# On-chip expansion of the sliding-window mask and bf16 identity from a compact fp32 input, with the matching attention start-up synchronisation

A Trainium2 kernel in raw Bass, reviewed for correctness before it was run.

## The reference

~~~python
import math
import jax, jax.numpy as jnp
from jax import lax
import numpy as np
D_MODEL = 1024
BATCH = 1
SEQ = 1024
DEPTH = 1
DEC_BATCH = 1
DEC_SEQ = 512
PAST_LEN = 128
D_FF = 2816
N_HEADS_A = 8
N_KV_A = 2
HEAD_DIM_A = 64
GROUP_A = N_HEADS_A // N_KV_A
WINDOW = 128
BLOCK = 128
N_HEADS_B = 8
Q_LORA = 256
KV_LORA = 128
NOPE_B = 64
ROPE_B = 32
QK_DIM_B = NOPE_B + ROPE_B
V_DIM_B = 64
ROPE_THETA = 10000.0
EPS = 1e-6
A_Q = N_HEADS_A * HEAD_DIM_A
A_KV = N_KV_A * HEAD_DIM_A
IN_WIDTH = A_Q + 2 * A_KV + Q_LORA + KV_LORA + ROPE_B
MIX_WIDTH = N_HEADS_A * HEAD_DIM_A + N_HEADS_B * V_DIM_B
N_MOD = 9
kernel_name = "hymba_swa_mla_macaron_adaln_encoder"
def rmsnorm(x, g):
    xf = x.astype(jnp.float32)
    y = xf * lax.rsqrt(jnp.mean(xf * xf, axis=-1, keepdims=True) + EPS)
    return (y * g.astype(jnp.float32)).astype(x.dtype)
def modulate(h, shift, scale):
    return h * (1 + scale[:, None, :]) + shift[:, None, :]
def rope(x):
    S, d = x.shape[1], x.shape[-1]
    pos = jnp.arange(S, dtype=jnp.float32)
    inv = ROPE_THETA ** (-jnp.arange(0, d, 2, dtype=jnp.float32) / d)
    ang = pos[:, None] * inv[None, :]
    cos = jnp.cos(ang)[None, :, None, :]
    sin = jnp.sin(ang)[None, :, None, :]
    xf = x.astype(jnp.float32)
    x1, x2 = xf[..., : d // 2], xf[..., d // 2:]
    out = jnp.concatenate([x1 * cos - x2 * sin, x2 * cos + x1 * sin], axis=-1)
    return out.astype(x.dtype)
def swiglu(h, wg, wu, wd):
    return (jax.nn.silu(h @ wg) * (h @ wu)) @ wd
def window_attention(q, k, v, sink):
    B, S, H, d = q.shape
    nb = S // BLOCK
    qb = q.reshape(B, nb, BLOCK, N_KV_A, GROUP_A, d)
    pad = ((0, 0), (BLOCK, BLOCK), (0, 0), (0, 0))
    kp = jnp.pad(k, pad).reshape(B, nb + 2, BLOCK, N_KV_A, d)
    vp = jnp.pad(v, pad).reshape(B, nb + 2, BLOCK, N_KV_A, d)
    kw = jnp.concatenate([kp[:, :-2], kp[:, 1:-1], kp[:, 2:]], axis=2)
    vw = jnp.concatenate([vp[:, :-2], vp[:, 1:-1], vp[:, 2:]], axis=2)
    s = jnp.einsum('bnqhgd,bnjhd->bnhgqj', qb, kw).astype(jnp.float32) / math.sqrt(d)
    qi = jnp.arange(BLOCK)[:, None]
    kj = jnp.arange(3 * BLOCK)[None, :]
    band = jnp.abs(kj - BLOCK - qi) <= WINDOW
    kpos = jnp.arange(nb)[:, None] * BLOCK + jnp.arange(3 * BLOCK)[None, :] - BLOCK
    inside = (kpos >= 0) & (kpos < S)
    mask = band[None, :, :] & inside[:, None, :]
    s = jnp.where(mask[None, :, None, None, :, :], s, -1e30)
    sk = sink.astype(jnp.float32).reshape(N_KV_A, GROUP_A)[None, None, :, :, None, None]
    m = jnp.maximum(jnp.max(s, axis=-1, keepdims=True), sk)
    p = jnp.exp(s - m)
    p = p / (jnp.sum(p, axis=-1, keepdims=True) + jnp.exp(sk - m))
    o = jnp.einsum('bnhgqj,bnjhd->bnqhgd', p.astype(v.dtype), vw)
    return o.reshape(B, S, H * d)
def dense_attention(q, k, v):
    B, S, H, dq = q.shape
    nb = S // BLOCK
    qb = q.reshape(B, nb, BLOCK, H, dq).transpose(1, 0, 2, 3, 4)
    scale = 1.0 / math.sqrt(dq)
    def one(qblk):
        s = jnp.einsum('bqhd,bkhd->bhqk', qblk, k).astype(jnp.float32) * scale
        p = jax.nn.softmax(s, axis=-1)
        return jnp.einsum('bhqk,bkhd->bqhd', p.astype(v.dtype), v)
    o = lax.map(one, qb)
    return o.transpose(1, 0, 2, 3, 4).reshape(B, S, H * v.shape[-1])
def token_mixing(h, w_in, swa_q_norm, swa_k_norm, swa_sink, mla_q_lora_norm, mla_w_uq,
                 mla_kv_lora_norm, mla_w_ukv, mla_q_norm, mla_k_norm, w_out):
    B, S, _ = h.shape
    z = h @ w_in
    cuts = np.cumsum([A_Q, A_KV, A_KV, Q_LORA, KV_LORA]).tolist()
    qa, ka, va, cq, ckv, kr = jnp.split(z, cuts, axis=-1)
    qa = rope(rmsnorm(qa.reshape(B, S, N_HEADS_A, HEAD_DIM_A), swa_q_norm))
    ka = rope(rmsnorm(ka.reshape(B, S, N_KV_A, HEAD_DIM_A), swa_k_norm))
    va = va.reshape(B, S, N_KV_A, HEAD_DIM_A)
    oa = window_attention(qa, ka, va, swa_sink)
    qb = (rmsnorm(cq, mla_q_lora_norm) @ mla_w_uq).reshape(B, S, N_HEADS_B, QK_DIM_B)
    kv = (rmsnorm(ckv, mla_kv_lora_norm) @ mla_w_ukv).reshape(B, S, N_HEADS_B, NOPE_B + V_DIM_B)
    k_nope, vb = kv[..., :NOPE_B], kv[..., NOPE_B:]
    k_rope = jnp.broadcast_to(kr[:, :, None, :], (B, S, N_HEADS_B, ROPE_B))
    kb = jnp.concatenate([k_nope, k_rope], axis=-1)
    qb = rmsnorm(qb, mla_q_norm)
    kb = rmsnorm(kb, mla_k_norm)
    qb = jnp.concatenate([qb[..., :NOPE_B], rope(qb[..., NOPE_B:])], axis=-1)
    kb = jnp.concatenate([kb[..., :NOPE_B], rope(kb[..., NOPE_B:])], axis=-1)
    ob = dense_attention(qb, kb, vb)
    return jnp.concatenate([oa, ob], axis=-1) @ w_out
def setup_inputs(seed: int = 0) -> dict:
    key = jax.random.key(seed)
    ks = jax.random.split(key, 32)
    f32 = jnp.float32
    def nrm(k, shape, std):
        return jax.random.normal(k, shape, f32) * std
    def gain(k, dim):
        return 1.0 + 0.02 * jax.random.normal(k, (DEPTH, dim), f32)
    L = DEPTH
    return {
        "x_prompt": nrm(ks[0], (BATCH, SEQ, D_MODEL), 1.0),
        "x_sample": nrm(ks[1], (DEC_BATCH, DEC_SEQ, D_MODEL), 1.0),
        "c_prompt": nrm(ks[2], (BATCH, D_MODEL), 1.0),
        "c_sample": nrm(ks[3], (DEC_BATCH, D_MODEL), 1.0),
        "ada_w": nrm(ks[4], (L, D_MODEL, N_MOD * D_MODEL), D_MODEL ** -0.5),
        "ada_b": nrm(ks[5], (L, N_MOD * D_MODEL), 0.02),
        "ffn1_norm": gain(ks[6], D_MODEL),
        "ffn1_wg": nrm(ks[7], (L, D_MODEL, D_FF), D_MODEL ** -0.5),
        "ffn1_wu": nrm(ks[8], (L, D_MODEL, D_FF), D_MODEL ** -0.5),
        "ffn1_wd": nrm(ks[9], (L, D_FF, D_MODEL), D_FF ** -0.5),
        "mix_norm": gain(ks[10], D_MODEL),
        "w_in": nrm(ks[11], (L, D_MODEL, IN_WIDTH), D_MODEL ** -0.5),
        "swa_q_norm": gain(ks[12], HEAD_DIM_A),
        "swa_k_norm": gain(ks[13], HEAD_DIM_A),
        "swa_sink": nrm(ks[14], (L, N_HEADS_A), 0.5),
        "mla_q_lora_norm": gain(ks[15], Q_LORA),
        "mla_w_uq": nrm(ks[16], (L, Q_LORA, N_HEADS_B * QK_DIM_B), Q_LORA ** -0.5),
        "mla_kv_lora_norm": gain(ks[17], KV_LORA),
        "mla_w_ukv": nrm(ks[18], (L, KV_LORA, N_HEADS_B * (NOPE_B + V_DIM_B)), KV_LORA ** -0.5),
        "mla_q_norm": gain(ks[19], QK_DIM_B),
        "mla_k_norm": gain(ks[20], QK_DIM_B),
        "w_out": nrm(ks[21], (L, MIX_WIDTH, D_MODEL), MIX_WIDTH ** -0.5),
        "ffn2_norm": gain(ks[22], D_MODEL),
        "ffn2_wg": nrm(ks[23], (L, D_MODEL, D_FF), D_MODEL ** -0.5),
        "ffn2_wu": nrm(ks[24], (L, D_MODEL, D_FF), D_MODEL ** -0.5),
        "ffn2_wd": nrm(ks[25], (L, D_FF, D_MODEL), D_FF ** -0.5),
        "final_norm": gain(ks[26], D_MODEL),
    }
def reference(x_prompt, x_sample, c_prompt, c_sample, ada_w, ada_b, ffn1_norm, ffn1_wg, ffn1_wu,
              ffn1_wd, mix_norm, w_in, swa_q_norm, swa_k_norm, swa_sink, mla_q_lora_norm, mla_w_uq,
              mla_kv_lora_norm, mla_w_ukv, mla_q_norm, mla_k_norm, w_out, ffn2_norm, ffn2_wg,
              ffn2_wu, ffn2_wd, final_norm):
    def trunk(x, c):
        for l in range(DEPTH):
            mod = jax.nn.silu(c) @ ada_w[l] + ada_b[l]
            sh1, sc1, g1, sh2, sc2, g2, sh3, sc3, g3 = jnp.split(mod, N_MOD, axis=-1)
            h = modulate(rmsnorm(x, ffn1_norm[l]), sh1, sc1)
            x = x + 0.5 * g1[:, None, :] * swiglu(h, ffn1_wg[l], ffn1_wu[l], ffn1_wd[l])
            h = modulate(rmsnorm(x, mix_norm[l]), sh2, sc2)
            y = token_mixing(h, w_in[l], swa_q_norm[l], swa_k_norm[l], swa_sink[l],
                             mla_q_lora_norm[l], mla_w_uq[l], mla_kv_lora_norm[l], mla_w_ukv[l],
                             mla_q_norm[l], mla_k_norm[l], w_out[l])
            x = x + g2[:, None, :] * y
            h = modulate(rmsnorm(x, ffn2_norm[l]), sh3, sc3)
            x = x + 0.5 * g3[:, None, :] * swiglu(h, ffn2_wg[l], ffn2_wu[l], ffn2_wd[l])
            x = rmsnorm(x, final_norm[l])
        return x
    y_prompt = trunk(x_prompt, c_prompt)
    y_sample = trunk(x_sample, c_sample)
    return (y_prompt, y_sample)
_drawn_inputs = setup_inputs
def setup_inputs(seed=0):
    import zlib
    import numpy as np
    out = dict(_drawn_inputs(seed))
    spreads = {}
    factors = {'ffn1_norm': 6.682,
     'mix_norm': 8.0,
     'swa_q_norm': 8.0,
     'swa_k_norm': 8.0,
     'swa_sink': 8.0,
     'mla_q_lora_norm': 8.0,
     'mla_kv_lora_norm': 8.0,
     'mla_q_norm': 8.0,
     'mla_k_norm': 8.0,
     'ffn2_norm': 7.522,
     'final_norm': 2.823}
    for name, (base, spread) in spreads.items():
        noise = np.random.default_rng([zlib.crc32(name.encode()), seed]).standard_normal(out[name].shape)
        drawn = base * np.exp(spread * noise) if base else spread * noise
        out[name] = __import__('jax').numpy.asarray(drawn.astype(out[name].dtype))
    for name, factor in factors.items():
        out[name] = (out[name] * factor).astype(out[name].dtype)
    return out
~~~

## The kernel before

This version passed the check below.

Parts that the change does not touch are left out, as marked.

~~~python
from contextlib import ExitStack
import concourse.bass as bass
import numpy as np
from concourse import mybir
F32 = mybir.dt.float32
F32R = mybir.dt.float32r
BF16 = mybir.dt.bfloat16
ALU = mybir.AluOpType
ACT = mybir.ActivationFunctionType
AX_X = mybir.AxisListType.X
P = 128
D = 1024
KD = D // P
S_PROMPT, S_SAMPLE = 1024, 512
TOK = S_PROMPT + S_SAMPLE
CH = 512
NCH = TOK // CH
NT = TOK // P
TPC = CH // P
F = 2816
FT = F // P
N_MOD = 9
NJ = N_MOD * KD
EPS = 1e-6
HA, KVA, DA = 8, 2, 64
HB, NOPE, ROPE, VB = 8, 64, 32, 64
QKB = NOPE + ROPE
QL, KVL = 256, 128
W_IN = HA * DA + 2 * KVA * DA + QL + KVL + ROPE
SH1, SC1, G1, SH2, SC2, G2, SH3, SC3, G3 = range(N_MOD)
ROW_G = NJ
ROW_QL = ROW_G + 3 * KD
ROW_KVL = ROW_QL + QL // P
ROW_QN = ROW_KVL + 1
ROW_KN = ROW_QN + 1
ROW_C = ROW_KN + 1
NROW = ROW_C + 2 * KD
def build(nc, io):
    with ExitStack() as ctx:
        def sem(name):
            return ctx.enter_context(nc.semaphore(name))
        def sb(scope, name, shape, dt=F32):
            return scope.enter_context(nc.sbuf_tensor(name, shape, dt))
        PS = ctx.enter_context(nc.psum_tensor("PS", [P, 8, 512], F32))
        ident = sb(ctx, "ident", [P, P])
        ones = sb(ctx, "ones", [P, P])
        eps_col = sb(ctx, "eps_col", [P, 3])
# ... lines 48 to 54 left out
        XT = sb(ctx, "XT", [P, KD, TOK])
        s0 = ExitStack()
        ADA_SLOTS = 6
# ... lines 58 to 61 left out
        H_lo = sb(sH, "H_lo", [P, KD, TOK], F32R)
        sW = ExitStack()
        W_hi = sb(sW, "W_hi", [P, 3, KD * P], F32R)
        W_lo = sb(sW, "W_lo", [P, 3, KD * P], F32R)
        raw = sb(sW, "raw", [P, 2, KD * P])
        tmp = sb(sW, "tmp", [P, 2, CH])
        s2 = ExitStack()
        rows = sb(s2, "rows", [P, P])
        silu_c = sb(s2, "silu_c", [P, 2, KD])
        x_in = sb(s2, "x_in", [P, 2, D])
        x_sq = sb(s2, "x_sq", [P, 2, CH])
        rstd = sb(s2, "rstd", [P, CH])
        xn = sb(s2, "xn", [P, 2, CH])
        s2.close()
        s3 = ExitStack()
        hid_hi = sb(s3, "hid_hi", [P, 2, TOK], F32R)
        hid_lo = sb(s3, "hid_lo", [P, 2, TOK], F32R)
        s3.close()
        s4 = ExitStack()
        x_out = sb(s4, "x_out", [P, 2, KD, P])
        y_sb = sb(s4, "y_sb", [P, 2, D])
        y_sq = sb(s4, "y_sq", [P, D])
        fgain = sb(s4, "fgain", [P, D])
        s4.close()
        sW.close()
        sA = ExitStack()
        mask = sb(sA, "mask", [P, NT, 2, P], BF16)
        ident16 = sb(sA, "ident16", [P, P], BF16)
        sink = sb(sA, "sink", [P, HA])
        sa = sb(sA, "sa", [P, 4, 16])
        kk = sb(sA, "kk", [P, 2, 2 * S_PROMPT])
        vv = sb(sA, "vv", [P, 2, S_PROMPT])
        qa = sb(sA, "qa", [P, 4, P])
        qb = sb(sA, "qb", [P, 2, 2, P])
        probs = sb(sA, "probs", [P, 2, S_PROMPT])
        pT = sb(sA, "pT", [P, 2, S_PROMPT])
        o_sb = sb(sA, "o_sb", [P, 2, P])
        sA.close()
        sH.close()
        sM = ExitStack()
        win_hi = sb(sM, "win_hi", [P, KD, W_IN], F32R)
        win_lo = sb(sM, "win_lo", [P, KD, W_IN], F32R)
        uq_hi = sb(sM, "uq_hi", [P, 2, HB * QKB], F32R)
        uq_lo = sb(sM, "uq_lo", [P, 2, HB * QKB], F32R)
        ukv_hi = sb(sM, "ukv_hi", [P, HB * (NOPE + VB)], F32R)
        ukv_lo = sb(sM, "ukv_lo", [P, HB * (NOPE + VB)], F32R)
        zeros = sb(sM, "zeros", [P, 2 * P])
        xs = sb(sM, "xs", [P, KD, P])
        rt = sb(sM, "rt", [P, P])
        hn = sb(sM, "hn", [P, KD, P])
        ht_hi = sb(sM, "ht_hi", [P, KD, P], F32R)
        ht_lo = sb(sM, "ht_lo", [P, KD, P], F32R)
        z_sb = sb(sM, "z_sb", [P, W_IN])
        z_sq = sb(sM, "z_sq", [P, 640 + QL + KVL + ROPE])
        st = sb(sM, "st", [P, 32])
# ... lines 117 to 139 left out
        scr_qa = nc.dram_tensor("scr_qa", (NT, P, 4 * P), F32, kind="Internal").ap()
        scr_ka = nc.dram_tensor("scr_ka", (NT + 2, P, 2 * P), F32, kind="Internal").ap()
        scr_va = nc.dram_tensor("scr_va", (NT + 2, P, KVA * DA), F32, kind="Internal").ap()
        scr_qb = nc.dram_tensor("scr_qb", (NT, QKB, HB, P), F32, kind="Internal").ap()
        scr_kb = nc.dram_tensor("scr_kb", (QKB, HB, TOK), F32, kind="Internal").ap()
        scr_vb = nc.dram_tensor("scr_vb", (NT, P, HB * VB), F32, kind="Internal").ap()
        w_in, w_uq, w_ukv = io["w_in"][0], io["mla_w_uq"][0], io["mla_w_ukv"][0]
        WH = W_IN // 2
        mix_pieces = [(w_in[k * P:(k + 1) * P, i * WH:(i + 1) * WH], WH,
# ... lines 149 to 152 left out
        N_MW = len(mix_pieces)
        Z_COLS = ((0, 512), (512, 768), (768, W_IN))
        row_plan = [(io["ada_b"].rearrange("a (r m) -> (a r) m", m=P), 0, NJ, P),
                    (io["ffn1_norm"].rearrange("a (r m) -> (a r) m", m=P), ROW_G, KD, P),
                    (io["mix_norm"].rearrange("a (r m) -> (a r) m", m=P), ROW_G + KD, KD, P),
                    (io["ffn2_norm"].rearrange("a (r m) -> (a r) m", m=P), ROW_G + 2 * KD, KD, P),
                    (io["mla_q_lora_norm"].rearrange("a (r m) -> (a r) m", m=P), ROW_QL, QL // P, P),
                    (io["mla_kv_lora_norm"], ROW_KVL, 1, P),
                    (io["mla_q_norm"][:, 0:NOPE], ROW_QN, 1, NOPE),
                    (io["mla_k_norm"][:, 0:NOPE], ROW_KN, 1, NOPE),
                    (io["c_prompt"].rearrange("a (r m) -> (a r) m", m=P), ROW_C, KD, P),
                    (io["c_sample"].rearrange("a (r m) -> (a r) m", m=P), ROW_C + KD, KD, P)]
        rows_landed = sem("rows_landed")
        consts_landed = sem("consts_landed")
# ... lines 167 to 223 left out
        vN = Steps("dve", "dve_norm", "rstd", "xr", "xrs", "h")
        vZ = Steps("dve", "dve_proj", "c_rstd", "ckv", "sums", "qk_rstd", "k_normed", "rot2", "rot1", "k_dup")
        vL = Steps("dve", "dve_latent", "cT_lo")
        vM = Steps("dve", "dve_mla", "q_sum", "rot2", "rot1", "q_rope", "q_rstd", "k_red", "k_sum", "k_rstd", "k_rope")
        vT = Steps("dve", "dve_mla_T", "kT")
        gN = Steps("pool", "pool_norm", "h_lo")
        gZ = Steps("pool", "pool_proj", "tables", "kr1", "kr2")
        gM = Steps("pool", "pool_mla", "table")
        pSc = Steps("pe", "scores_done", "scores")
        pPr = Steps("pe", "probs_turned", "pT")
        pOu = Steps("pe", "outputs_done", "out")
        pX = Steps("pe", "outputs_turned", "oT")
        aE = Steps("act", "exps_done", "exp")
        aP = Steps("act", "pT_copied_act", "pT")
        aX = Steps("act", "oT_hi_done", "o_hi")
        vB = Steps("dve", "bias_done", "bias")
        vR = Steps("dve", "recip_done", "recip")
        vP = Steps("dve", "pT_copied_dve", "pT")
        vO = Steps("dve", "outputs_scaled", "o")
        vX = Steps("dve", "oT_lo_done", "o_lo")
        swa_chain, mla_chain, den_chain = sem("swa_chain"), sem("mla_chain"), sem("den_chain")
        mw_landed = [sem(f"mw_landed{i}") for i in range(2)]
        mw_hi_ready, mw_ready = sem("mw_hi_ready"), sem("mw_ready")
        rope_landed, ropeb_landed, gains_landed = sem("rope_landed"), sem("ropeb_landed"), sem("gains_landed")
        zeros_ready, pads_written = sem("zeros_ready"), sem("pads_written")
        va_written, sw_written, vb_written = sem("va_written"), sem("sw_written"), sem("vb_written")
        mq_written, mk_written = sem("mq_written"), sem("mk_written")
        att_consts, k_landed, v_landed = sem("att_consts"), sem("k_landed"), sem("v_landed")
        window_k_landed = [sem(f"window_k_landed{i}") for i in range(2)]
        window_v_landed = [sem(f"window_v_landed{i}") for i in range(2)]
        qa_landed = [sem(f"qa_landed{i}") for i in range(4)]
        qb_landed = [sem(f"qb_landed{i}") for i in range(2)]
        wo_landed = [sem(f"wo_landed{i}") for i in range(2)]
        wo_hi, wo_ready, wo_done, wo_added = sem("wo_hi"), sem("wo_ready"), sem("wo_done"), sem("wo_added")
        x_staged, y_turned, y_scaled, y_summed = sem("x_staged"), sem("y_turned"), sem("y_scaled"), sem("y_summed")
        y_root, y_rstd, fgain_landed = sem("y_root"), sem("y_rstd"), sem("fgain_landed")
        y_written = [sem(f"y_written{i}") for i in range(2)]
        block = ctx.enter_context(nc.Block())
        RS, WS, DS = 2, 3, 2
        NPAIR = FT // 2
        UNITS = 6
        PER_FFN = NPAIR * UNITS
        STEPS = NCH * 4 + NCH * KD
        def gu_step(f, it, n, c):
            return it * STEPS + (f * NPAIR * STEPS + STEPS + n * NCH + c + 1)
        def down_step(f, it, i):
            return it * STEPS + (f * NPAIR * STEPS + STEPS + 4 * NCH + i + 1)
        def pair_start(f, it):
            return it * STEPS + (f * NPAIR * STEPS + STEPS)
        def ffn_loads(sp, f):
            wg, wu, wd = (io[f"ffn{f + 1}_{w}"][0] for w in ("wg", "wu", "wd"))
            wg = wg.rearrange("(k p) f -> p k f", p=P)
            wu = wu.rearrange("(k p) f -> p k f", p=P)
            with sp.Fori(0, NPAIR) as it:
                for n in range(UNITS):
                    sp.wait_ge(w_ready, it * UNITS + (f * PER_FFN + n + 1))
                    if n < 4:
                        src = (wg, wu)[n % 2][:, :, bass.ds((it * 2 + n // 2) * P, P)]
                        dst = raw[:, n % RS, :].rearrange("p (k m) -> p k m", k=KD)
                    else:
                        src = wd[bass.ds((it * 2 + n - 4) * P, P), :]
                        dst = raw[:, n % RS, :]
                    sp.dma_start(dst, src).then_inc(raw_landed[n % RS], 16)
        def ffn_split_hi(act, f, it, n):
            act.wait_ge(raw_landed[n % RS], (it * (UNITS // RS) + (f * PER_FFN + n - n % RS) // RS + 1) * 16)
            act.wait_ge(ffn_steps, pair_start(f, it - 1) + 4 * NCH if n == 0 else
                        pair_start(f, it) + (0, 0, 0, NCH, 2 * NCH, 3 * NCH)[n])
            act.activation(W_hi[:, n % WS, :], raw[:, n % RS, :], ACT.Copy).then_inc(w_hi_ready, 1)
        def ffn_split_lo(pool, f):
            base = f * PER_FFN
            with pool.Fori(0, NPAIR) as it:
                for n in range(UNITS):
                    pool.wait_ge(w_hi_ready, it * UNITS + (base + n + 1))
                    pool.tensor_tensor(W_lo[:, n % WS, :], raw[:, n % RS, :], W_hi[:, n % WS, :].bitcast(F32),
                                       ALU.subtract).then_inc(w_ready, 1)
        def three_pass(pe, out, w_hi, w_lo, m_hi, m_lo, first, last):
            pe.matmul(out, w_hi, m_hi, start=first, stop=False)
            pe.matmul(out, w_hi, m_lo, start=False, stop=False)
            return pe.matmul(out, w_lo, m_hi, start=False, stop=last)
        def ffn_pe(pe, f):
            with pe.Fori(0, NPAIR) as it:
# ... lines 305 to 414 left out
        ADA_G = NJ * P // CH
        ada_src = io["ada_w"][0].rearrange("(k p) n -> p k n", p=P)
        def start_loads(sp):
            sp.wait_ge(consts_set, 1)
            for src, r0, nr, w in row_plan:
                sp.dma_start(rows[r0:r0 + nr, 0:w], src).then_inc(rows_landed, 16)
            sp.dma_start(ident[:, :], io["ident"]).then_inc(consts_landed, 16)
            for x, first, tiles in ((io["x_prompt"], 0, S_PROMPT // P), (io["x_sample"], S_PROMPT // P, S_SAMPLE // P)):
                with sp.Fori(0, tiles // 2) as it:
                    for i in range(2):
                        sp.wait_ge(x_turned, it * 2 + (first + i + 1))
                        sp.dma_start(x_in[:, i, :], x[0, bass.ds((it * 2 + i) * P, P), :]).then_inc(x_landed[i], 16)
            with sp.Fori(0, ADA_G // ADA_SLOTS) as it:
# ... lines 428 to 431 left out
        def start_pe(pe):
# ... lines 433 to 437 left out
            pe.wait_ge(consts_landed, 16)
            pe.transpose(PS[:, 4, 0:NROW], rows[0:NROW, :], ident[0:NROW, 0:NROW]).then_inc(par_psum, 1)
            with pe.Fori(0, NT // 2) as it:
                for i in range(2):
# ... lines 442 to 444 left out
                    for k in range(KD):
                        mm = pe.transpose(PS[:, 2 * i + k // 4, (k % 4) * P:(k % 4 + 1) * P],
                                          x_in[:, i, k * P:(k + 1) * P], ident[:, :])
                    mm.then_inc(x_turned, 1)
            pe.wait_ge(silu_ready, 1)
# ... lines 450 to 505 left out
        WP = W_IN // 2
# ... lines 507 to 538 left out
        def pe_latent(pe, u):
            pe.wait_ge(vZ.sem, vZ.at(u, "ckv"))
            pe.wait_ge(aN.sem, aN.at(min(u + 1, NT - 1) if isinstance(u, int) else u + 1, "root"))
            for j in range(3):
                c0 = 768 + j * P
# ... lines 544 to 668 left out
        def dve_z(dve, u):
# ... lines 670 to 684 left out
            dve.wait_ge(vZ.sem, vZ.at(u, "qk_rstd"))
            dve.tensor_tensor(zk, zk, st[:, 8:10, None].to_broadcast([P, 2, DA]), ALU.mult).then_inc(*vZ.tick("k_normed"))
            dve.wait_ge(gZ.sem, gZ.at(u, "tables"))
            dve.wait_ge(vZ.sem, vZ.at(u, "k_normed"))
# ... lines 689 to 714 left out
        def dve_m(dve, u):
# ... lines 716 to 724 left out
            dve.wait_ge(vM.sem, vM.at(u, "rot2"))
            dve.tensor_tensor(qr, qr, tab_bq[:, 0:1, :].to_broadcast([P, HB, ROPE]), ALU.mult).then_inc(*vM.tick("rot1"))
            dve.wait_ge(vM.sem, vM.at(u, "rot1"))
            dve.tensor_tensor(qr, qr, m_t[:, :, :], ALU.add).then_inc(*vM.tick("q_rope"))
# ... lines 729 to 743 left out
            dve.tensor_tensor(kb_sb[:, :, NOPE:QKB], krr[:, bass.ds(u, 1), :].to_broadcast([P, HB, ROPE]),
                              rk.to_broadcast([P, HB, ROPE]), ALU.mult).then_inc(*vM.tick("k_rope"))
        def dve_t(dve, u):
            dve.wait_ge(pT_.sem, pT_.at(u, "kT"))
# ... lines 748 to 782 left out
        def sp_rope(sp, u):
            sp.wait_ge(gZ.sem, gZ.at(u - 1, "tables"))
            sp.dma_start(rope_in[:, :], io["rope"][bass.ds(u, 1)].rearrange("a p d -> p (a d)")).then_inc(rope_landed, 16)
        def sp_ropeb(sp, u):
            sp.wait_ge(gM.sem, gM.at(u - 1, "table"))
# ... lines 788 to 828 left out
        def mix_pool(pool):
            pool.wait_ge(mw_ready, N_MW)
            pool.wait_ge(acc_done, DS + NPAIR * NCH * KD)
            pool.memset(zeros[:, :], 0.0).then_inc(zeros_ready, 1)
            pool.wait_ge(gains_landed, 16 * 12)
            turns(pool, [(pool_m, 2), (pool_n, -1), (pool_z, 0)])
        def write_pads(sp):
            sp.wait_ge(zeros_ready, 1)
            for t in (0, NT + 1):
                sp.dma_start(scr_ka[t], zeros[:, :]).then_inc(pads_written, 16)
                sp.dma_start(scr_va[t], zeros[:, 0:P]).then_inc(pads_written, 16)
        def mix_dma(sp):
            sp.wait_ge(mw_ready, N_MW)
            sp.wait_ge(acc_done, DS + NPAIR * NCH * KD)
            gain = {"a": (DA, ("swa_q_norm", "swa_k_norm"), gw_a, 0), "b": (ROPE, ("mla_q_norm", "mla_k_norm"), gw_b, NOPE)}
            for d, names, dst, c0 in gain.values():
                for s, name in enumerate(names):
                    g, hd = io[name][0, :], d // 2
                    sp.dma_start(dst[:, s, 0, :], g[c0:c0 + d].partition_broadcast(P)).then_inc(gains_landed, 16)
                    sp.dma_start(dst[:, s, 1, 0:hd], g[c0 + hd:c0 + d].partition_broadcast(P)).then_inc(gains_landed, 16)
# ... lines 849 to 853 left out
        class Kind:
            def __init__(self, name, unit0, groups, x0, tile0, nk, q0, kv0):
                self.name, self.unit0, self.groups, self.x0, self.tile0, self.nk = name, unit0, groups, x0, tile0, nk
                self.q0, self.kv0 = q0, kv0
        PAIRS = HB // 2
        swa = Kind("swa", 0, NT // 2, 0, 0, 3, 0, 0)
        mla_p = Kind("mla", 4 * NT, PAIRS * (S_PROMPT // P) // 4, 4 * NT, 0, S_PROMPT // P, 0, 0)
        mla_s = Kind("mla", mla_p.unit0 + 8 * mla_p.groups, PAIRS * (S_SAMPLE // P) // 4,
                     mla_p.x0 + 4 * mla_p.groups, S_PROMPT // P, S_SAMPLE // P, 2 * mla_p.groups, PAIRS)
        kinds = (swa, mla_p, mla_s)
        NV = mla_s.unit0 + 8 * mla_s.groups
        NX = mla_s.x0 + 4 * mla_s.groups
        class Unit:
            def __init__(self, kind, g, k):
# ... lines 868 to 871 left out
                if kind is swa:
# ... lines 873 to 878 left out
                    self.o_slot = k % 2
                else:
                    gpp = kind.nk // 4
                    self.x = g * 4 + (kind.x0 + k // 2)
                    pair = g // gpp
                    self.tile = (g % gpp) * 4 + (kind.tile0 + k // 2)
                    self.kt_out, self.kv_slot = pair + 4, pair % 2
                    self.head, self.last_of_pair = pair * 2 + k % 2, k % 2 == 1
                    self.kv_no, self.q_no = pair + kind.kv0, g * 2 + (kind.q0 + k // 4)
                    self.q_slot = self.o_slot = (k // 2) % 2
        def unit_of(v):
# ... lines 890 to 906 left out
        def q_loaded(eng, un):
            eng.wait_ge(qa_landed[un.j] if un.kind is swa else qb_landed[un.q_slot], un.q_no * 16 + 16)
        def pe_scores(pe, un):
            b = 2 * un.par
            q_loaded(pe, un)
            pe.wait_ge(window_k_landed[un.kv_slot] if un.kind is swa else k_landed, un.kv_no * 16 + 16)
            pe.wait_ge(aE.sem, aE.at(un.v - 2, "exp"))
            if un.kind is swa:
                for e in range(2):
                    rows_, g = slice(e * DA, (e + 1) * DA), un.j // 2
                    win = kk[rows_, un.kv_slot, 0:3 * 2 * P].rearrange("p (t g c) -> p t g c", t=3, g=2)
                    pe.matmul(PS[:, b + e, 0:3 * P], qa[rows_, un.j, :], win[:, :, g, :], start=True, stop=True)
                    pe.matmul(PS[:, b + e, 0:P], ident16[:, :], mask[:, bass.ds(un.tile, 1), 0, :], start=False,
                              stop=True, skip_group_check=True)
                    mm = pe.matmul(PS[:, b + e, 2 * P:3 * P], ident16[:, :], mask[:, bass.ds(un.tile, 1), 1, :],
                                   start=False, stop=True, skip_group_check=True)
            else:
                for half in range(un.kind.nk // 4):
                    c0 = un.par * un.kind.nk * P + half * CH
# ... lines 926 to 928 left out
        def pe_probs(pe, un):
            pe.wait_ge(aE.sem, aE.at(un.v, "exp"))
            pe.wait_ge(aP.sem, aP.at(un.v - 1, "pT"))
            pe.wait_ge(vP.sem, vP.at(un.v - 1, "pT"))
            n = 6 if un.kind is swa else un.kind.nk
            per = 3 if un.kind is swa else 4 if n == 8 else 2
            for j in range(n):
                mm = pe.transpose(PS[:, 4 + j // per, (j % per) * P:(j % per + 1) * P],
                                  probs[:, un.par, j * P:(j + 1) * P], ident[:, :])
            mm.then_inc(*pPr.tick("pT"))
        def pe_out(pe, un):
            pe.wait_ge(aP.sem, aP.at(un.v, "pT"))
            pe.wait_ge(vP.sem, vP.at(un.v, "pT"))
            pe.wait_ge(window_v_landed[un.kv_slot] if un.kind is swa else v_landed, un.kv_no * 16 + 16)
            bank = PS[:, 6 + un.par, :]
            out_read(pe, un, 2)
            if un.kind is swa:
                g = un.j // 2
                for e in range(2):
                    for t in range(3):
                        mm = pe.matmul(bank[:, e * DA:(e + 1) * DA], pT[:, un.par, (3 * e + t) * P:(3 * e + t + 1) * P],
                                       vv[:, un.kv_slot, t * P + g * DA:t * P + (g + 1) * DA],
                                       start=(t == 0), stop=(t == 2))
            else:
                for t in range(un.kind.nk):
                    mm = pe.matmul(bank[:, 0:VB], pT[:, un.par, t * P:(t + 1) * P],
# ... lines 955 to 957 left out
        def out_read(eng, un, ago):
            eng.wait_ge(vO.sem, vO.at(un.v - ago, "o"))
            eng.wait_ge(vX.sem, vX.at(un.x - (1 if un.kind is not swa and un.last_of_pair else 2), "o_lo"))
        def pe_turn(pe, un):
            if un.last_of_pair:
                pe.wait_ge(vO.sem, vO.at(un.v, "o"))
                pe.transpose(PS[:, 6 + un.par, P:2 * P], o_sb[:, un.o_slot, :], ident[:, :]).then_inc(*pX.tick("oT"))
        def act_exp(act, un):
            b, s = 2 * un.par, un.k % 4
            act.wait_ge(vB.sem, vB.at(un.v, "bias"))
            act.wait_ge(pPr.sem, pPr.at(un.v - 2, "pT"))
            if un.kind is swa:
# ... lines 970 to 973 left out
                act.activation(sa[:, s, 10:12], sa[:, s, 6:8], ACT.Exp).then_inc(*aE.tick("exp"))
            else:
                n = un.kind.nk * P
                act.activation(probs[:, un.par, 0:n], PS[:, b:b + n // CH, :].rearrange("p b c -> p (b c)"), ACT.Exp,
                               bias=sa[:, s, 4:5], scale=rq_b[:, bass.ds(un.tile * HB + un.head, 1)],
                               accum_out=sa[:, s, 8:9]).then_inc(*aE.tick("exp"))
        def pT_half(un, b):
            n = (3 if un.kind is swa else un.kind.nk // 2) * P
            return pT[:, un.par, b * n:(b + 1) * n], PS[:, 4 + b, 0:n]
        def act_pT(act, un):
# ... lines 984 to 992 left out
        def slice_of(i):
            return slice(i, i + 1) if isinstance(i, int) else bass.ds(i, 1)
        def dve_max(dve, un):
            b, s = 2 * un.par, un.k % 4
            S_ = sa[:, s, :]
            dve.wait_ge(pSc.sem, pSc.at(un.v, "scores"))
            dve.wait_ge(vR.sem, vR.at(un.v - 4, "recip"))
            if un.kind is swa:
# ... lines 1001 to 1010 left out
                dve.tensor_scalar(S_[:, 4:6], S_[:, 2:4], -1.0, None, ALU.mult).then_inc(*vB.tick("bias"))
            else:
                x = un.v - mla_p.unit0
                nb = un.kind.nk // 4
# ... lines 1015 to 1019 left out
        def dve_recip(dve, un):
            s = un.k % 4
            dve.wait_ge(aE.sem, aE.at(un.v, "exp"))
            if un.kind is swa:
                dve.tensor_tensor(sa[:, s, 12:14], sa[:, s, 8:10], sa[:, s, 10:12], ALU.add).then_inc(den_chain, 1)
                dve.wait_ge(den_chain, un.v + 1)
                dve.reciprocal(sa[:, s, 12:14], sa[:, s, 12:14]).then_inc(*vR.tick("recip"))
            else:
                dve.reciprocal(sa[:, s, 12:13], sa[:, s, 8:9]).then_inc(*vR.tick("recip"))
        def dve_pT(dve, un):
# ... lines 1030 to 1033 left out
        def dve_o(dve, un):
            s = un.k % 4
            dve.wait_ge(pOu.sem, pOu.at(un.v, "out"))
            dve.wait_ge(vR.sem, vR.at(un.v, "recip"))
            dve.wait_ge(pX.sem, pX.at(un.x - 2, "oT"))
            if un.kind is swa:
                for e in range(2):
                    i = dve.tensor_scalar(o_sb[:, un.o_slot, e * DA:(e + 1) * DA], PS[:, 6 + un.par, e * DA:(e + 1) * DA],
                                          sa[:, s, 12 + e:13 + e], None, ALU.mult)
            else:
                e = un.par
                i = dve.tensor_scalar(o_sb[:, un.o_slot, e * VB:(e + 1) * VB], PS[:, 6 + e, 0:VB], sa[:, s, 12:13],
                                      None, ALU.mult)
            i.then_inc(*vO.tick("o"))
        def dve_oT(dve, un):
            if un.last_of_pair:
                dve.wait_ge(aX.sem, aX.at(un.x, "o_hi"))
                kt, col = slice_of(un.kt_out), o_col(un.tile)
                dve.tensor_tensor(H_lo[:, kt, col], PS[:, 6 + un.par, P:2 * P].unsqueeze(1), H_hi[:, kt, col].bitcast(F32),
                                  ALU.subtract).then_inc(*vX.tick("o_lo"))
        def attention_loads(sp):
            sp.wait_ge(va_written, 16 * (NT + 1))
            sp.wait_ge(sw_written, 32 * (NT + 1))
            sp.wait_ge(mq_written, 16 * (NT + 1))
            sp.wait_ge(mk_written, 16 * (NT + 1))
            sp.wait_ge(vb_written, 16 * (NT + 1))
            sp.wait_ge(pads_written, 16 * 4)
            sp.dma_start(sink[:, :], io["swa_sink"][0, :].partition_broadcast(P)).then_inc(att_consts, 16)
            sp.dma_start(mask[:, :, :, :], io["mask"]).then_inc(att_consts, 16)
            sp.dma_start(ident16[:, :], io["ident16"]).then_inc(att_consts, 16)
            def window(g, slot):
                if not isinstance(g, int):
                    sp.wait_ge(pOu.sem, pOu.at(g * 4 - 5, "out"))
                sp.dma_start(kk[:, slot, 0:3 * 2 * P].rearrange("p (t c) -> p t c", t=3),
                             scr_ka[bass.ds(g, 3)].rearrange("t p c -> p t c")).then_inc(window_k_landed[slot], 16)
                sp.dma_start(vv[:, slot, 0:3 * P].rearrange("p (t c) -> p t c", t=3),
                             scr_va[bass.ds(g, 3)].rearrange("t p c -> p t c")).then_inc(window_v_landed[slot], 16)
            def block_q(g):
                for k in range(4):
                    sp.wait_ge(pSc.sem, pSc.at(g * 4 + (k - 4), "scores"))
                    sp.dma_start(qa[:, k, :], scr_qa[bass.ds(g, 1), :, k * P:(k + 1) * P].rearrange("a p c -> p (a c)")) \
                      .then_inc(qa_landed[k], 16)
            def head_pair(kind, pair, prev_last):
                n = kind.nk * P
                sp.wait_ge(pOu.sem, pOu.at(prev_last, "out"))
                sp.wait_ge(k_landed, (kind.kv0 + pair) * 16)
                sp.wait_ge(v_landed, (kind.kv0 + pair) * 16)
                c0 = kind.tile0 * P
                sp.dma_start(kk[0:QKB, pair % 2, 0:2 * n].rearrange("p (h c) -> p h c", h=2),
                             scr_kb[:, 2 * pair:2 * pair + 2, c0:c0 + n]).then_inc(k_landed, 16)
                sp.dma_start(vv[:, pair % 2, 0:n].rearrange("p (t c) -> p t c", t=kind.nk),
                             scr_vb[kind.tile0:kind.tile0 + kind.nk, :, pair * 2 * VB:(pair + 1) * 2 * VB]
                             .rearrange("t p c -> p t c")).then_inc(v_landed, 16)
            def tile_q(kind, pair, i):
                g = i + pair * (kind.nk // 2)
                for e in range(2):
                    sp.wait_ge(pSc.sem, pSc.at(g * 4 + (kind.unit0 + 2 * e + 1 - 4), "scores"))
                    sp.dma_start(qb[0:QKB, e, :, :],
                                 scr_qb[bass.ds(i * 2 + (kind.tile0 + e), 1), :, 2 * pair:2 * pair + 2, :]
                                 .rearrange("a p h c -> p (a h) c")).then_inc(qb_landed[e], 16)
            for g in range(2):
                window(g, g)
                block_q(g)
            with sp.Fori(1, NT // 2) as it:
                for n in range(2):
                    window(it * 2 + n, n)
                    block_q(it * 2 + n)
            order = [(kind, pair) for kind in (mla_p, mla_s) for pair in range(PAIRS)]
            first_unit = [kind.unit0 + pair * 2 * kind.nk for kind, pair in order]
            head_pair(mla_p, 0, first_unit[0] - 5)
            for n, (kind, pair) in enumerate(order):
                tile_q(kind, pair, 0)
                if n + 1 < len(order):
                    head_pair(*order[n + 1], first_unit[n] - 1)
                with sp.Fori(1, kind.nk // 2) as i:
                    tile_q(kind, pair, i)
        def attention_pe(pe):
            pe.wait_ge(att_consts, 48)
            attention_turns(pe, [(pe_out, 2), (pe_scores, 0), (pe_probs, 1), (pe_turn, 3)])
        def attention_act(act):
            attention_turns(act, [(act_exp, 0), (act_pT, 1), (act_oT, 3)])
        def attention_dve(dve):
            dve.wait_ge(att_consts, 48)
            attention_turns(dve, [(dve_max, 0), (dve_recip, 1), (dve_pT, 1), (dve_o, 2), (dve_oT, 3)])
        def wo_loads(sp):
            sp.wait_ge(pX.sem, pX.at(NX - 1, "oT"))
            sp.wait_ge(vP.sem, vP.at(NV - 1, "pT"))
            sp.wait_ge(pOu.sem, pOu.at(NV - 1, "out"))
            wo = io["w_out"][0].rearrange("(k p) n -> p k n", p=P)
            with sp.Fori(0, KD // 2) as it:
                for n in range(2):
                    sp.wait_ge(wo_ready, it * 2 + (n + 1))
                    sp.dma_start(raw[:, n, :].rearrange("p (k m) -> p k m", k=KD), wo[:, :, bass.ds((it * 2 + n) * P, P)]) \
                      .then_inc(wo_landed[n], 16)
        def wo_split_hi(act):
            act.wait_ge(pX.sem, pX.at(NX - 1, "oT"))
            act.wait_ge(pOu.sem, pOu.at(NV - 1, "out"))
            with act.Fori(0, KD // 2) as it:
                for n in range(2):
                    act.wait_ge(wo_landed[n], it * 16 + 16)
                    act.wait_ge(wo_done, it * 6 + (3 * n + 3))
                    act.activation(W_hi[:, n, :], raw[:, n, :], ACT.Copy).then_inc(wo_hi, 1)
        def wo_split_lo(pool):
            pool.sem_inc(wo_ready, 2)
            with pool.Fori(0, KD // 2) as it:
                for n in range(2):
                    pool.wait_ge(wo_hi, it * 2 + (n + 1))
                    pool.tensor_tensor(W_lo[:, n, :], raw[:, n, :], W_hi[:, n, :].bitcast(F32), ALU.subtract) \
                        .then_inc(wo_ready, 1)
        def wo_pe(pe):
# ... lines 1144 to 1163 left out
        def last_pe(pe):
            pe.sem_inc(y_turned, 2)
            with pe.Fori(0, NT // 2) as it:
                for n in range(2):
                    pe.wait_ge(x_staged, it * 2 + (n + 1))
                    pe.wait_ge(y_scaled, it * 2 + (n + 1))
                    for k in range(KD):
                        mm = pe.transpose(PS[:, 2 * n + k // 4, (k % 4) * P:(k % 4 + 1) * P], x_out[:, n, k, :], ident[:, :])
                    mm.then_inc(y_turned, 1)
        def last_act(act):
# ... lines 1174 to 1197 left out
        def last_dma(sp):
            sp.wait_ge(acc_done, DS + 2 * NPAIR * NCH * KD)
            sp.dma_start(fgain[:, :], io["final_norm"][0, :].partition_broadcast(P)).then_inc(fgain_landed, 16)
            sp.sem_inc(y_written[0], 16)
            sp.sem_inc(y_written[1], 16)
            for y, first, tiles in ((io["y_prompt"], 0, S_PROMPT // P), (io["y_sample"], S_PROMPT // P, S_SAMPLE // P)):
                with sp.Fori(0, tiles // 2) as it:
                    for n in range(2):
                        sp.wait_ge(y_scaled, it * 2 + (first + n + 3))
                        sp.dma_start(y[0, bass.ds((it * 2 + n) * P, P), :], y_sb[:, n, :]).then_inc(y_written[n], 16)
            for n in range(2):
# ... lines 1209 to 1253 left out
        @block.vector
        def _(dve):
            start_counts(dve, "dve")
            dve.sem_inc(wo_added, 6)
            start_dve(dve)
            norm_dve(dve, 0)
            ffn_dve(dve, 0)
            mix_dve(dve)
            attention_dve(dve)
            wo_dve(dve)
            norm_dve(dve, 1)
            ffn_dve(dve, 1)
            last_dve(dve)
        @block.gpsimd
        def _(pool):
            start_counts(pool, "pool")
            pool.sem_inc(w_ready, RS)
            ffn_split_lo(pool, 0)
            mix_weight_lo(pool)
            mix_pool(pool)
            wo_split_lo(pool)
            ffn_split_lo(pool, 1)
INPUTS = ["x_prompt", "x_sample", "c_prompt", "c_sample", "ada_w", "ada_b", "ffn1_norm", "ffn1_wg", "ffn1_wu",
          "ffn1_wd", "mix_norm", "w_in", "swa_q_norm", "swa_k_norm", "swa_sink", "mla_q_lora_norm", "mla_w_uq",
          "mla_kv_lora_norm", "mla_w_ukv", "mla_q_norm", "mla_k_norm", "w_out", "ffn2_norm", "ffn2_wg", "ffn2_wu",
          "ffn2_wd", "final_norm"]
def shape_constants():
    import ml_dtypes
    out = {"ident": np.eye(P, dtype=np.float32)}
    pos = np.concatenate([np.arange(S_PROMPT), np.arange(S_SAMPLE)]).astype(np.float32)
    tabs = []
    for d in (DA, ROPE):
        inv = (np.float32(10000.0) ** (-np.arange(0, d, 2, dtype=np.float32) / np.float32(d))).astype(np.float32)
        ang = (pos[:, None] * inv[None, :]).astype(np.float32)
        cs, sn = np.cos(ang).astype(np.float32), np.sin(ang).astype(np.float32)
        tabs += [cs, cs, -sn, sn]
    out["rope"] = np.concatenate(tabs, axis=1).reshape(NT, P, 2 * DA + 2 * ROPE)
    q, k = np.arange(P)[:, None], np.arange(P)[None, :]
    mask = np.zeros((P, NT, 2, P), np.float32)
    for t in range(NT):
        first, last = t in (0, S_PROMPT // P), t in (S_PROMPT // P - 1, NT - 1)
        mask[:, t, 0, :] = -1e30 if first else np.where(k >= q, 0.0, -1e30)
        mask[:, t, 1, :] = -1e30 if last else np.where(k <= q, 0.0, -1e30)
    out["mask"] = mask.astype(ml_dtypes.bfloat16)
    out["ident16"] = np.eye(P, dtype=ml_dtypes.bfloat16)
    return out
def kernel(**inputs):
    import concourse.bacc as bacc
    from concourse.bass_utils import run_bass_kernel_spmd as run
    nc = bacc.Bacc("TRN2", target_bir_lowering=False, num_devices=1)
    arrays, io = {}, {}
    def given(name, a):
        arrays[f"in_{name}"] = a
        io[name] = nc.dram_tensor(f"in_{name}", a.shape, mybir.dt.from_np(a.dtype), kind="ExternalInput").ap()
    for name in INPUTS:
        given(name, np.ascontiguousarray(inputs[name]))
    for name, a in shape_constants().items():
        given(name, a)
    for name, s in (("y_prompt", S_PROMPT), ("y_sample", S_SAMPLE)):
        io[name] = nc.dram_tensor(f"out_{name}", (1, s, D), F32, kind="ExternalOutput").ap()
    build(nc, io)
    r = run(nc, [arrays], core_ids=[0])
    return r.results[0]["out_y_prompt"], r.results[0]["out_y_sample"]
~~~

## The change

The host used to ship a bf16 mask for all twelve query tiles plus a bf16 identity. It now sends only three 128x128 fp32 patterns: left band, right band and fully blocked. VectorE casts the resident `ident` into `ident16`, broadcasts the two bands over all tiles of `mask`, and overwrites the four sequence-edge entries with the blocked pattern. A new semaphore, `mask_ready`, releases TensorE once the tables are complete, and the waits for a count of zero in `head_pair` are dropped.

~~~diff
--- before.py
+++ after.py
@@ -85,8 +85,9 @@
         s4.close()
         sW.close()
         sA = ExitStack()
         mask = sb(sA, "mask", [P, NT, 2, P], BF16)
+        mask3 = sb(sA, "mask3", [P, 3, P])
         ident16 = sb(sA, "ident16", [P, P], BF16)
         sink = sb(sA, "sink", [P, HA])
         sa = sb(sA, "sa", [P, 4, 16])
         kk = sb(sA, "kk", [P, 2, 2 * S_PROMPT])
@@ -247,8 +248,9 @@
         rope_landed, ropeb_landed, gains_landed = sem("rope_landed"), sem("ropeb_landed"), sem("gains_landed")
         zeros_ready, pads_written = sem("zeros_ready"), sem("pads_written")
         va_written, sw_written, vb_written = sem("va_written"), sem("sw_written"), sem("vb_written")
         mq_written, mk_written = sem("mq_written"), sem("mk_written")
+        mask_ready = sem("mask_ready")
         att_consts, k_landed, v_landed = sem("att_consts"), sem("k_landed"), sem("v_landed")
         window_k_landed = [sem(f"window_k_landed{i}") for i in range(2)]
         window_v_landed = [sem(f"window_v_landed{i}") for i in range(2)]
         qa_landed = [sem(f"qa_landed{i}") for i in range(4)]
@@ -1058,10 +1060,9 @@
             sp.wait_ge(mk_written, 16 * (NT + 1))
             sp.wait_ge(vb_written, 16 * (NT + 1))
             sp.wait_ge(pads_written, 16 * 4)
             sp.dma_start(sink[:, :], io["swa_sink"][0, :].partition_broadcast(P)).then_inc(att_consts, 16)
-            sp.dma_start(mask[:, :, :, :], io["mask"]).then_inc(att_consts, 16)
-            sp.dma_start(ident16[:, :], io["ident16"]).then_inc(att_consts, 16)
+            sp.dma_start(mask3[:, :, :], io["mask"]).then_inc(att_consts, 16)
             def window(g, slot):
                 if not isinstance(g, int):
                     sp.wait_ge(pOu.sem, pOu.at(g * 4 - 5, "out"))
                 sp.dma_start(kk[:, slot, 0:3 * 2 * P].rearrange("p (t c) -> p t c", t=3),
@@ -1075,10 +1076,11 @@
                       .then_inc(qa_landed[k], 16)
             def head_pair(kind, pair, prev_last):
                 n = kind.nk * P
                 sp.wait_ge(pOu.sem, pOu.at(prev_last, "out"))
-                sp.wait_ge(k_landed, (kind.kv0 + pair) * 16)
-                sp.wait_ge(v_landed, (kind.kv0 + pair) * 16)
+                if kind.kv0 + pair:
+                    sp.wait_ge(k_landed, (kind.kv0 + pair) * 16)
+                    sp.wait_ge(v_landed, (kind.kv0 + pair) * 16)
                 c0 = kind.tile0 * P
                 sp.dma_start(kk[0:QKB, pair % 2, 0:2 * n].rearrange("p (h c) -> p h c", h=2),
                              scr_kb[:, 2 * pair:2 * pair + 2, c0:c0 + n]).then_inc(k_landed, 16)
                 sp.dma_start(vv[:, pair % 2, 0:n].rearrange("p (t c) -> p t c", t=kind.nk),
@@ -1107,14 +1109,23 @@
                     head_pair(*order[n + 1], first_unit[n] - 1)
                 with sp.Fori(1, kind.nk // 2) as i:
                     tile_q(kind, pair, i)
         def attention_pe(pe):
-            pe.wait_ge(att_consts, 48)
+            pe.wait_ge(mask_ready, 2)
             attention_turns(pe, [(pe_out, 2), (pe_scores, 0), (pe_probs, 1), (pe_turn, 3)])
         def attention_act(act):
             attention_turns(act, [(act_exp, 0), (act_pT, 1), (act_oT, 3)])
         def attention_dve(dve):
-            dve.wait_ge(att_consts, 48)
+            dve.wait_ge(att_consts, 32)
+            dve.tensor_copy(ident16[:, :], ident[:, :])
+            dve.tensor_copy(mask[:, :, 0, :], mask3[:, 0:1, :].to_broadcast([P, NT, P]))
+            dve.tensor_copy(mask[:, :, 1, :], mask3[:, 1:2, :].to_broadcast([P, NT, P])).then_inc(mask_ready, 1)
+            dve.wait_ge(mask_ready, 1)
+            for first in (0, S_PROMPT // P):
+                dve.tensor_copy(mask[:, first, 0, :], mask3[:, 2, :])
+            for last in (S_PROMPT // P - 1, NT - 1):
+                i = dve.tensor_copy(mask[:, last, 1, :], mask3[:, 2, :])
+            i.then_inc(mask_ready, 1)
             attention_turns(dve, [(dve_max, 0), (dve_recip, 1), (dve_pT, 1), (dve_o, 2), (dve_oT, 3)])
         def wo_loads(sp):
             sp.wait_ge(pX.sem, pX.at(NX - 1, "oT"))
             sp.wait_ge(vP.sem, vP.at(NV - 1, "pT"))
@@ -1277,9 +1288,8 @@
           "ffn1_wd", "mix_norm", "w_in", "swa_q_norm", "swa_k_norm", "swa_sink", "mla_q_lora_norm", "mla_w_uq",
           "mla_kv_lora_norm", "mla_w_ukv", "mla_q_norm", "mla_k_norm", "w_out", "ffn2_norm", "ffn2_wg", "ffn2_wu",
           "ffn2_wd", "final_norm"]
 def shape_constants():
-    import ml_dtypes
     out = {"ident": np.eye(P, dtype=np.float32)}
     pos = np.concatenate([np.arange(S_PROMPT), np.arange(S_SAMPLE)]).astype(np.float32)
     tabs = []
     for d in (DA, ROPE):
@@ -1288,15 +1298,10 @@
         cs, sn = np.cos(ang).astype(np.float32), np.sin(ang).astype(np.float32)
         tabs += [cs, cs, -sn, sn]
     out["rope"] = np.concatenate(tabs, axis=1).reshape(NT, P, 2 * DA + 2 * ROPE)
     q, k = np.arange(P)[:, None], np.arange(P)[None, :]
-    mask = np.zeros((P, NT, 2, P), np.float32)
-    for t in range(NT):
-        first, last = t in (0, S_PROMPT // P), t in (S_PROMPT // P - 1, NT - 1)
-        mask[:, t, 0, :] = -1e30 if first else np.where(k >= q, 0.0, -1e30)
-        mask[:, t, 1, :] = -1e30 if last else np.where(k <= q, 0.0, -1e30)
-    out["mask"] = mask.astype(ml_dtypes.bfloat16)
-    out["ident16"] = np.eye(P, dtype=ml_dtypes.bfloat16)
+    out["mask"] = np.stack([np.where(k >= q, 0.0, -1e30), np.where(k <= q, 0.0, -1e30), np.full((P, P), -1e30)],
+                           axis=1).astype(np.float32)
     return out
 def kernel(**inputs):
     import concourse.bacc as bacc
     from concourse.bass_utils import run_bass_kernel_spmd as run
~~~

## The check

The check is the build for the chip, then a run in the instruction-level simulator with its race detector on. The run must end, and the outputs must be finite and agree with the reference within bounds. The ways it can end:

A. it passes
B. a data race: two accesses to the same memory (SBUF, PSUM or DRAM) that nothing orders, a PSUM bank conflict among them
C. a semaphore race: a wait that different increments can meet, or an increment or clear that is not ordered with a wait and can change what the wait sees
D. deadlock or hang: instructions wait on each other for ever, whether the build finds the cycle, the simulator stops, or the run times out
E. NaN or inf turns up in an output or on the way
F. wrong values: finite, but they differ from the reference by more than the check allows
G. a read of memory that was never written or still holds another tile's data, or an access out of bounds
H. the build refuses the kernel: no space, an operand or instruction that the hardware rules do not allow, or a check of the builder such as low-precision accumulation
I. the chip stops the program with an error

## The review, before the run

**Counts.** `attention_loads` now issues two DMAs on `att_consts`, `sink` and `mask3`, so the total is 32 and `dve.wait_ge(att_consts, 32)` needs both. PE no longer waits on `att_consts`. `mask_ready` rises to 1 on the third copy and to 2 on the last edge copy. DVE waits for 1 before its second increment exists, and `pe.wait_ge(mask_ready, 2)` can be met only by both. No loop surrounds this code. SP's loads do not depend on `mask_ready`, so no cycle forms.

**Writes to `mask` and `ident16`.** The first three copies carry one increment, on the third. VectorE finishes in order, and `dve_o` already relies on one increment after two `tensor_scalar` instructions. The edge copies overwrite parts of both broadcasts, and `dve.wait_ge(mask_ready, 1)` stands between them. The edge entries `(0, 0)`, `(8, 0)`, `(7, 1)` and `(11, 1)` are disjoint. PE reads `ident16` and `mask` only after the last increment.

**Read of `ident`.** DVE never waits directly on `consts_landed`. PE does, then transposes and increments `x_turned`, which SP observes. SP's later DMAs raise `att_consts`, so the order is transitive. Nothing shown rewrites `ident`.

**Moved addresses.** `mask3` takes 3*128*4 = 1536 bytes per partition. Relative to the start of `sW`, and without padding, the layout is:
- `mask3` at 6144–7680 and `ident16` at 7680–7936.
- `sa` at 7968–8224 and `kk` at 8224–24608.
- `vv` at 24608–32800 and `qa` from 32800.
- `o_sb` ending at 54304.

The `hid` pair ends at 61440, so the SBUF peak does not grow on this side.

**Reuse by the output projection.** `W_hi` slots 0 and 1 (0–8192) cover `mask`, `mask3`, `ident16`, `sink` and most of `sa`. ACT writes them after `pX.at(NX - 1, "oT")` and `pOu.at(NV - 1, "out")`. DVE's read of `mask3` precedes `mask_ready`, hence every PE score. The last `sa` read, in `dve_o`, precedes the last `pe_turn`. `raw` (24576–32768) now covers the last 32 bytes of `kk` and most of `vv`, and SP waits for the last `pOu` before loading it. `W_lo` still lies in `kk`, and Pool follows ACT through `wo_hi`.

**Reuse of mixing storage.** `sA` also lies over `sM`; `mask3` falls on the end of `hn` and `ident16` on `ht_hi`. SP writes nothing before all the `*_written` waits. DVE's writes follow `att_consts`, and ACT's follow `vB`. PE's reads of `ht_hi` feed the data whose DMAs SP waited for.

**Least trusted place.** The `sM` lines after `st` and the placement of `rq_b`, which attention still reads, are not shown. `sA` grows by 1536 bytes at its end. A live buffer sitting just past the old end would now be overwritten by the end of `pT` or by `o_sb`. A per-tile scale needed in a later phase most naturally belongs to the persistent scope, but no visible line proves it.

**Shapes and dtypes.** `np.stack(..., axis=1)` gives (128, 3, 128) fp32, matching `mask3`. `mask[:, :, 0, :]` is [P, NT, P], the same as the broadcast source, and `tab_bq[:, 0:1, :].to_broadcast` uses the same idiom. The destination is SBUF, so the 4-byte PSUM write rule does not apply. All of `mask` and `ident16` is written before it is read.

**Numerics.** The identity is exact in bf16. Zero is exact, and -1e30 rounds to a finite bf16 as before. Row is query and column is key, so the bands keep their orientation. Tiles 0 and 8 block the left neighbour, and tiles 7 and 11 the right, as in the old host loop.

**`head_pair`.** The skipped waits are only those for count 0; all later pairs keep theirs.

**Build.** One semaphore is added. The visible code names well under a hundred, against 256 per core. No use of `io["ident16"]` remains in the visible code.

A 90%, B 3%, C 1%, D 1%, E 0.5%, F 2%, G 1%, H 1%, I 0.5%.

Forecast: A

## The result

The version passed the check.

## Which parts matter

Each of these was run through the same check:

- the change without its part at lines 1062 to 1080 (from `sp.dma_start(mask[:, :, :, :], io["mask"]).then_inc(att_consts, 16)`) of the kernel before: was refused by the build ("AssertionError: in_.size() = 49152, out.size() = 393216 in_.shape = (128, 3, 128), out.shape = (128, 12, 2, 128) /   line 1319, in kernel: build(nc, io) /   line 1221, in build: @block.sync")
- the change without its part at lines 1111 to 1111 (from `pe.wait_ge(att_consts, 48)`) of the kernel before: deadlocked ("DeadlockException: Deadlock detected! / simulate(): machine quiescent with 6 timeline(s) still parked — deadlock: /   core 0 I-10304: parked on SemWait { wait: SyncWait { sync_type: semaphore, id: 204, ant_name: Some("wo_hi"), wait_mode: sem_ge_reg, wait_value: None, wait_reg: Some("Pool_tmp_10301") }, receive_overhead_ns: 35 }")
- the change without its part at lines 1116 to 1116 (from `dve.wait_ge(att_consts, 48)`) of the kernel before: deadlocked ("DeadlockException: Deadlock detected! / simulate(): machine quiescent with 6 timeline(s) still parked — deadlock: /   core 0 I-10296: parked on SemWait { wait: SyncWait { sync_type: semaphore, id: 204, ant_name: Some("wo_hi"), wait_mode: sem_ge_reg, wait_value: None, wait_reg: Some("Pool_tmp_10293") }, receive_overhead_ns: 35 }")

## Why

**Counts at the start of attention.** `attention_loads` now puts two DMAs on `att_consts`, `sink` and `mask3`, so the semaphore stops at 32. Both old waits for 48 therefore had to go. The PE run tests its wait alone; the DVE run also took away the increments of `mask_ready`, so it does not isolate the DVE wait.

With `pe.wait_ge(att_consts, 48)` kept, the run deadlocked. That wait is the first line of `attention_pe`, ahead of every score, transpose and `oT` tick that PE makes in attention. ACT's `wo_split_hi` begins with `act.wait_ge(pX.sem, pX.at(NX - 1, "oT"))`, and only after it raises `wo_hi`. Pool parks on `wo_hi` in `wo_split_lo`. The printed Pool line is thus the end of a chain that starts at PE. The other parked timelines are not printed, so this attribution rests on the counts.

With the old `dve.wait_ge(att_consts, 48)` in place of the DVE part, DVE stops before its attention work. Nothing then raises `mask_ready`, and PE stops at `pe.wait_ge(mask_ready, 2)` as well. The same Pool symptom was printed.

**No cycle through SP.** The DMAs of `sink` and `mask3` stand in `attention_loads` before `window` and `block_q`, whose later trips wait on PE progress. DVE's 32 therefore arrives without PE having done any attention work. Issuing `mask3` behind those loops could have closed a cycle (not run).

**The compact input.** `io["mask"]` is now (128, 3, 128) and is loaded into `mask3` of that shape. Keeping the old load was refused by the build: 49152 elements against 393216. Host array and load had to change together. That left-out part also held the `if kind.kv0 + pair:` edit. The refusal says nothing about that edit, which by reading only drops waits for a count of zero.

**Order of the table writes.** The edge copies overwrite slices of the broadcast copies on the same engine. `dve.wait_ge(mask_ready, 1)` separates them, with the increment on the third copy. PE waits for 2, which only the last edge copy supplies. Letting PE go at 1 would have let it read `mask` while edges were being written (not run).

**Values.** The edge entries are tiles 0 and 8 on the left and 7 and 11 on the right, as in the old host loop. A wrong tile number would have left a sequence edge open to another sequence's keys or to the padding (not run). The identity and zero are exact in bf16, and -1e30 stays finite.

**Moved storage.** `mask3` adds 1536 bytes per partition ahead of `ident16`, so everything after it in `sA` moves. The new end, 54304 bytes past the start of `sW`, is below the 61440 where the `hid` pair ends. `wo_loads` waits for the last `oT`, `pT` and `out` before it refills `raw`, which now overlaps the end of `kk` and most of `vv`. The pass with the race detector on supports the new overlaps, including those with mixing storage whose declarations are not all printed.

**Not settled.** No run removed the `mask_ready` wait on DVE, any single edge copy or the `head_pair` edit on its own. Whether each is needed is not shown.

## On a chip

PE's release rests on one increment at the end of each group of DVE copies, so a chip run must confirm that the earlier copies have landed by then. The Trainium skill's "VectorE: DVE Perf Modes" page says that consecutive VectorE instructions with no semaphore can leave a later read stale. The broadcasts and the edge copies are a write after a write, which that measurement does not cover, so the wait between them is the cautious choice. Nothing shown measures this sequence on a chip.

## The review in hindsight

The review forecast A, and that was right. The deciding step was the count: "the total is 32" with both consumers moved off 48, and `mask_ready` reaching 2 only after the last edge copy. The two deadlocked runs show how much hung on those numbers.

One sentence was too broad: "SP's loads do not depend on `mask_ready`, so no cycle forms." Later trips of `window` and `block_q` wait for attention units' counts on `pOu` and `pSc`, which PE reaches only after `mask_ready` reaches 2. What breaks the cycle is narrower: the `sink` and `mask3` DMAs come before those loops in SP's code order.

The place it trusted least, a live buffer just past the old end of `sA`, gave no trouble in this run.

## What to carry to other kernels

When a load is dropped from a group that shares a semaphore, recount every wait on that semaphore on every engine: here one stale 48 against a total of 32 was enough to deadlock. The parked line a tool prints may sit phases downstream, so trace back to the first engine whose count cannot be met. When a host constant changes shape, change its load in the same edit; here the build refused the mismatch.
